# A change to a kernel

A Trainium2 kernel in Tile. Each change is traced through the code before it is run; then its result is given, and at the end why.

## The inputs

From the reference program:

~~~python
D_MODEL = 1024
BATCH = 1
SEQ = 1024
DEPTH = 2
DEC_BATCH = 8
DEC_SEQ = 1
PAST_LEN = 512
PAGE_SIZE = 128
H_A = 4
DH_A = 64
H_B = 4
DK_B = 128
DV_B = 128
H_C = 8
DH_C = 64
H_D = 4
DK_D = 64
DV_D = 128
D_FF = 4 * D_MODEL
NUM_BUCKETS = 32
MAX_DISTANCE = 128
Q_BLOCK = 128
CHUNK = 64
EPS = 1e-6
NEG = -1e30
N_EVEN = (DEPTH + 1) // 2
N_ODD = DEPTH // 2
W_A = H_A * 2 * DH_A
W_B = H_B * DV_B
W_C = H_C * DH_C
W_D = H_D * DV_D
SPLIT_EVEN = (W_A, W_A, W_A, H_B * DK_B, H_B * DK_B, W_B, W_B)
SPLIT_ODD = (W_C, W_C, W_C, H_C, H_D * DK_D, H_D * DK_D, W_D, H_D, H_D, W_D)
D_IN_EVEN = sum(SPLIT_EVEN)
D_IN_ODD = sum(SPLIT_ODD)
kernel_name = 'hybrid_diffattn_hgrn2_fox_mlstm_step'
_first_inputs = setup_inputs
_narrow_inputs = setup_inputs
~~~

The reference program's inputs, by name, type and shape:

~~~text
x_prompt: float32 [1, 1024, 1024]
x_sample: float32 [8, 1, 1024]
cache_k_a: float32 [1, 40, 128, 4, 128]
cache_v_a: float32 [1, 40, 128, 4, 128]
state_s_b: float32 [1, 8, 4, 128, 128]
cache_k_c: float32 [1, 40, 128, 8, 64]
cache_v_c: float32 [1, 40, 128, 8, 64]
cache_logf_c: float32 [1, 40, 128, 8]
state_c_d: float32 [1, 8, 4, 64, 128]
state_n_d: float32 [1, 8, 4, 64]
state_m_d: float32 [1, 8, 4]
page_table: int32 [8, 4]
norm_mix: float32 [2, 1024]
w_in_even: float32 [1, 1024, 3584]
lambda_q1: float32 [1, 64]
lambda_k1: float32 [1, 64]
lambda_q2: float32 [1, 64]
lambda_k2: float32 [1, 64]
subln_a: float32 [1, 128]
rel_bias: float32 [32, 4]
lb_param: float32 [3, 512]
gnorm_b: float32 [1, 128]
w_out_even: float32 [1, 1024, 1024]
w_in_odd: float32 [1, 1024, 3088]
b_f_c: float32 [1, 8]
b_i_d: float32 [1, 4]
b_f_d: float32 [1, 4]
gnorm_d: float32 [1, 128]
w_out_odd: float32 [1, 1024, 1024]
norm_mlp: float32 [2, 1024]
w_up: float32 [2, 1024, 4096]
w_down: float32 [2, 4096, 1024]
norm_final: float32 [1024]
~~~

## The kernel

This version passes the check below. Parts that the changes do not touch are left out, as marked.

~~~python
import math
from contextlib import ExitStack
import numpy as np
import concourse.bass as bass
import concourse.tile as tile
from concourse import mybir
from concourse._compat import with_exitstack
F32 = mybir.dt.float32
F32R = mybir.dt.float32r
BF16 = mybir.dt.bfloat16
I32 = mybir.dt.int32
AF = mybir.ActivationFunctionType
# ... lines 13 to 17 left out
T = NP + NS
TB = 344
NTB = T // TB
KC = D // 128
# ... lines 22 to 29 left out
LAG = 2
# ... lines 31 to 34 left out
class Tags:
    def __init__(self, pools, tags):
        self.pools, self.where = pools, {t: p for p, ts in zip(pools, tags) for t in ts.split()}
    def tile(self, shape, dt, name, tag=None, **kw):
        pool = self.where.get(tag or name, self.pools[-1])
        return pool.tile(shape, dt, name=name, tag=tag or name, **kw)
class Step:
    def __init__(self, tc, ctx, I, O):
        self.tc, self.nc, self.I, self.O = tc, tc.nc, I, O
# ... lines 44 to 48 left out
        self.wl = ent(tc.tile_pool(name="wl", bufs=2))
        self.A = ent(tc.tile_pool(name="A", bufs=1))
        self.dr = ent(tc.tile_pool(name="dr", bufs=1, space=bass.MemoryType.DRAM))
        cp = self.cp
        self.ident = cp.tile([128, 128], F32, name="ident")
        nc.sync.dma_start(self.ident[:], I["c_ident"])
        self.ones = cp.tile([128, 128], F32, name="ones")
        nc.gpsimd.memset(self.ones[:], 1.0)
        self.col = cp.tile([128, NCOL], F32, name="col")
        nc.sync.dma_start(self.col[:], I["cols"])
        self.eps = cp.tile([128, 1], F32, name="eps")
        nc.gpsimd.memset(self.eps[:], EPS)
        self.idb = cp.tile([128, 128], BF16, name="idb")
        nc.vector.tensor_copy(self.idb[:], self.ident[:])
        self.tri = cp.tile([128, 128], BF16, name="tri")
        self.rb = cp.tile([128, T], F32, name="rb")
        self.xs = self.dr.tile([128, KC, T], F32, name="xs")
        self.os = [self.dr.tile([8, 128, T], F32, name=f"os{i}") for i in range(2)]
    def pool(self, st, name, bufs=1, psum=False):
        kw = dict(space=bass.MemoryType.PSUM) if psum else {}
        return st.enter_context(self.tc.tile_pool(name=name, bufs=bufs, reuse_waits="tile", **kw))
    def pools(self, st, name, *tags):
        return Tags([self.pool(st, f"{name}{i}") for i in range(len(tags) + 1)], tags)
    def wsplit(self, src, kk, m=128, parts=None):
        nc = self.nc
        r = self.wr.tile([128, 8, 128], F32, name="wr")
        h, l = parts or (self.wh.tile([128, 8, 128], F32R, name="wh"), self.wl.tile([128, 8, 128], F32R, name="wl"))
        nc.sync.dma_start(r[:, :kk, :m], src)
        nc.scalar.activation(h[:, :kk, :m], r[:, :kk, :m], AF.Copy)
        nc.gpsimd.tensor_tensor(l[:, :kk, :m], r[:, :kk, :m], raw(h[:, :kk, :m]), op=ALU.subtract)
        return h, l
    def mm3(self, out, h, l, ah, al, ks, sl, m=128):
        nc = self.nc
        n, last = 0, 3 * len(ks) - 1
        for k in ks:
            for w, a in ((h, ah[k]), (h, al[k]), (l, ah[k])):
                nc.tensor.matmul(out, lhsT=w[:, k, :m], rhs=a[:, sl], start=(n == 0), stop=(n == last))
                n += 1
    def project(self, ps, src, evict, m=128, w=None):
        h, l = w or self.wsplit(src, KC, m)
        for tb in range(NTB):
            sl = slice(tb * TB, (tb + 1) * TB)
            pt = ps.tile([128, 512], F32, name="acc", tag="acc")
            self.mm3(pt[:m, :TB], h, l, self.xh, self.xl, range(KC), sl, m)
            evict(pt[:m, :TB], sl)
            yield
    def project_rms(self, ps, src, evict, rms, w=None):
        h, l = w or self.wsplit(src, KC)
        pts = []
        for tb in range(NTB):
            pts.append(ps.tile([128, 512], F32, name="acc", tag="acc"))
            self.mm3(pts[tb][:, :TB], h, l, self.xh, self.xl, range(KC), slice(tb * TB, (tb + 1) * TB))
# ... lines 101 to 109 stand in the diff
        nc.sync.dma_start(dst, z[:])
    def now(self, gen):
        for _ in gen:
            pass
    def tick(self, n=1.0):
        for k in ("fill", "back"):
            rate, gens = getattr(self, k)
            credit = self.credit.get(k, 0.0) + rate * n
            while credit >= 1 and gens:
                try:
                    if next(gens[0]) == "wait":
                        break
                    credit -= 1
# ... lines 123 to 131 stand in the diff
        m = dst.shape[0]
        def ev(p, sl):
            if scale is None:
                nc.vector.tensor_tensor(dst[:, sl], p, rb[:m, sl], op=ALU.mult)
            else:
                nc.vector.scalar_tensor_tensor(dst[:, sl], p, scale, rb[:m, sl], op0=ALU.mult, op1=ALU.mult)
        return ev
    def gain(self, x, n, gcol, hi, lo):
        nc = self.nc
        g = self.col[:, gcol + n:gcol + n + 1]
        for sl in [slice(tb * TB, (tb + 1) * TB) for tb in range(NTB)] if n == KC - 1 else [slice(0, T)]:
            nc.scalar.activation(hi[:, sl], x[:, sl], AF.Copy, scale=g)
            nc.vector.scalar_tensor_tensor(lo[:, sl], x[:, sl], g, raw(hi[:, sl]), op0=ALU.mult, op1=ALU.subtract)
    def sumsq(self, pool, x, n, tags=(("sq", 1), ("ld", 2))):
        nc = self.nc
        if n == 0:
            self.sq = pool.tile([128, T], F32, name="sq", tag=tags[0][0], bufs=tags[0][1])
            nc.scalar.activation(self.sq[:], x, AF.Square)
        else:
            t = pool.tile([128, T], F32, name="sqt", tag=tags[1][0], bufs=tags[1][1])
            nc.scalar.activation(t[:], x, AF.Square)
            nc.vector.tensor_tensor(self.sq[:], self.sq[:], t[:], op=ALU.add)
    def rms(self, pool, ps, sq=None, t0=0, n=T):
        nc = self.nc
        sq = self.sq if sq is None else sq
        full, rest = divmod(n, 128)
        pt = ps.tile([128, 512], F32, name="acc", tag="acc")
        for c in range(full + 1):
            w = min(128, n - 128 * c)
            nc.tensor.matmul(pt[:w, c:c + 1], lhsT=sq[:, 128 * c:128 * c + w], rhs=self.ones[:, 0:1], start=True, stop=True)
        v = pool.tile([128, 9], F32, name="rv", tag="rv")
        nc.gpsimd.memset(v[:], 1.0)
        for w, cs in ((128, slice(0, full)), (rest, slice(full, full + 1))):
            nc.vector.tensor_scalar(v[:w, cs], pt[:w, cs], 1.0 / D, EPS, op0=ALU.mult, op1=ALU.add)
        h = pool.tile([128, 9], F32, name="rp", tag="rp")
        nc.gpsimd.memset(h[:], -0.5)
        nc.gpsimd.tensor_tensor(v[:, :full + 1], v[:, :full + 1], h[:, :full + 1], op=ALU.pow)
        for g in range(0, full + 1, 4):
            pt = ps.tile([128, 512], F32, name="acc", tag="acc")
            for j, c in enumerate(range(g, min(g + 4, full + 1))):
                w = min(128, n - 128 * c)
                d = pool.tile([128, 128], F32, name="rd", tag="rd", bufs=2)
                nc.vector.tensor_scalar(d[:, :w], self.ident[:, :w], v[:, c:c + 1], None, op0=ALU.mult)
                nc.tensor.matmul(pt[:, 128 * j:128 * j + w], lhsT=self.ones[:], rhs=d[:, :w], start=True, stop=True)
            w = min(512, n - 128 * g)
            nc.scalar.copy(self.rb[:, t0 + 128 * g:t0 + 128 * g + w], pt[:, :w])
    def head_norm(self, sm, po, pm, dst, gcol, gate, n, eps=None, thr=None):
        nc = self.nc
        sq = sm.tile([128, 512], F32, name="hsq", tag="hsq")
        nc.scalar.activation(sq[:, :n], po, AF.Square)
        ms = pm.tile([128, 512], F32, name="hms", tag="m")
        nc.tensor.matmul(ms[:, :n], lhsT=self.ones[:], rhs=sq[:, :n], start=True, stop=True)
        rs = sm.tile([128, 512], F32, name="hrs", tag="hrs")
        nc.scalar.activation(rs[:, :n], ms[:, :n], AF.Ln, scale=1.0 / 128, bias=self.eps[:] if eps is None else eps)
        nc.scalar.activation(rs[:, :n], rs[:, :n], AF.Exp, scale=-0.5)
        if thr is not None:
            nc.vector.scalar_tensor_tensor(rs[:, :n], ms[:, :n], thr, rs[:, :n], op0=ALU.is_le, op1=ALU.mult)
        if gate is None:
            nc.vector.scalar_tensor_tensor(dst, po, gcol, rs[:, :n], op0=ALU.mult, op1=ALU.mult)
        else:
            nc.vector.scalar_tensor_tensor(rs[:, :n], po, gcol, rs[:, :n], op0=ALU.mult, op1=ALU.mult)
            nc.gpsimd.tensor_tensor(dst, rs[:, :n], gate, op=ALU.mult)
    def hgrn_gates(self, ph, ps, pr, first):
        nc, I = self.nc, self.I
# ... lines 196 to 209 left out
        for h in range(4):
            z = ph.tile([128, T], F32, name="z", tag="z", bufs=2)
            if h:
                self.now(self.project(ps, I["w_in_e"][16 + h], self.scaled(z)))
            else:
                self.project_rms(ps, None, self.scaled(z), lambda: self.rms(ph, pr), w=first)
# ... lines 216 to 219 left out
        for h in range(4):
            z = ph.tile([128, T], F32, name="z", tag="z", bufs=2)
            self.now(self.project(ps, I["w_in_e"][24 + h], self.scaled(z)))
# ... lines 223 to 232 left out
    def hgrn_unit(self, h, u, ph, ps):
        nc, I, O = self.nc, self.I, self.O
# ... lines 235 to 238 left out
        f, q, it = t512("hf", 4), t512("hq", 6), t512("hi", 2)
        nc.sync.dma_start(f[:], self.fS[h, :, us])
        nc.sync.dma_start(q[:], self.qbS[h, :, us])
        nc.sync.dma_start(it[:], self.ibS[h, :, us])
        k = t512("hk", 5)
        nc.scalar.activation(k[:], f[:], AF.Copy, scale=-1.0, bias=1.0)
        yield
        ir = ph.tile([128, nch, 128], F32, name="hir", tag="hir", bufs=6)
        pt = ps.tile([128, 512], F32, name="pm", tag="m")
# ... lines 248 to 250 left out
        AT = ph.tile([128, nch, 128], F32, name="hA", tag="hA", bufs=6)
        pt = ps.tile([128, 512], F32, name="pm", tag="m")
# ... lines 253 to 257 left out
        yield
        pe, pes = f[:], ph.tile([128, N], F32, name="hpe", tag="hpe", bufs=5)
        used = 0
        for li, hh in enumerate(LEVELS):
            nb = N // (2 * hh)
            v = lambda ap: ap.rearrange("p (n t) -> p n t", t=2 * hh)
            Q, K = v(q[:]), v(k[:])
            pt = ps.tile([128, 512], F32, name="pm", tag="m")
            for c in range(nch):
                n0 = c * 64 // hh
                nc.tensor.matmul(pt[:, 64 * c:64 * c + 64].rearrange("p (n t) -> p n t", t=hh), lhsT=k[:, 128 * c:128 * c + 128],
                                 rhs=Q[:, n0:n0 + 64 // hh, hh:], start=True, stop=True)
            dst = AT[:].rearrange("p c (n t) -> p c n t", t=2 * hh)[:, :, :, hh:]
            msk = self.lmask[:, li, :].rearrange("p (n t) -> p n t", t=hh).unsqueeze(1).to_broadcast([128, nch, 64 // hh, hh])
            nc.vector.copy_predicated(dst, msk, pt[:, :64 * nch].rearrange("p (c n t) -> p c n t", c=nch, t=hh))
            p2 = pe.rearrange("p (n r) -> p n r", r=2)
            nc.vector.tensor_tensor(Q[:, :, hh:], Q[:, :, hh:], p2[:, :, 0:1].to_broadcast([128, nb, hh]), op=ALU.mult)
            nc.gpsimd.tensor_tensor(K[:, :, :hh], K[:, :, :hh], p2[:, :, 1:2].to_broadcast([128, nb, hh]), op=ALU.mult)
            nxt = pes[:, used:used + nb]
            nc.vector.tensor_tensor(nxt, p2[:, :, 0], p2[:, :, 1], op=ALU.mult)
            pe, used = nxt, used + nb
            yield
        kr = ph.tile([128, nch, 128], F32, name="hkr", tag="hkr", bufs=2)
        pt = ps.tile([128, 512], F32, name="pm", tag="m")
        for c in range(nch):
            nc.tensor.transpose(pt[:, 128 * c:128 * c + 128], k[:, 128 * c:128 * c + 128], self.ident[:])
        nc.scalar.copy(kr[:].rearrange("p c t -> p (c t)"), pt[:])
        gt = t512("hg", 2)
        nc.sync.dma_start(gt[:], self.gS[h, :, us])
        yield
        S = ph.tile([128, nch - 1, 128], F32, name="hS", tag="hS", bufs=3)
        end = ph.tile([128, 128], F32, name="hE", tag="hE", bufs=4)
        pt = ps.tile([128, 512], F32, name="pm", tag="m")
        for c in range(nch):
            nc.tensor.matmul(pt[:, 128 * c:128 * c + 128], lhsT=kr[:, c, :], rhs=ir[:, c, :], start=True, stop=True)
        prev = [self.hS[h][:] if u else None] + [S[:, c, :] for c in range(nch - 1)] + [end[:]]
        for c in range(nch):
            if prev[c] is None:
                nc.vector.tensor_copy(prev[1], pt[:, 0:128])
            else:
                nc.vector.scalar_tensor_tensor(prev[c + 1], prev[c], pe[:, c:c + 1], pt[:, 128 * c:128 * c + 128], op0=ALU.mult, op1=ALU.add)
        self.hS[h] = end
        if u:
            nc.sync.dma_start(O["psb"][h], end[:])
        yield
        po = ps.tile([128, 512], F32, name="pm", tag="m")
        for c in range(nch):
            o = po[:, 128 * c:128 * c + 128]
            nc.tensor.matmul(o, lhsT=ir[:, c, :], rhs=AT[:, c, :], start=True, stop=prev[c] is None)
            if prev[c] is not None:
                nc.tensor.matmul(o, lhsT=prev[c], rhs=q[:, 128 * c:128 * c + 128], start=False, stop=True)
        ot = ph.tile([128, 512], F32, name="ho", tag="ho", bufs=2)
# ... lines 310 to 319 stand in the diff
                    next(g)
                except StopIteration:
                    live.remove(g)
                self.tick()
            step += 1
    def hgrn_sample(self, ph, ps):
        nc, I, O = self.nc, self.I, self.O
        for t, src in ((self.qb_s, self.qbS), (self.ib_s, self.ibS), (self.fb_s, self.fS), (self.gb_s, self.gS)):
            nc.sync.dma_start(t[:].rearrange("p (h b) -> p h b", b=NS), src[:, :, NP:].rearrange("h p b -> p h b"))
        pt = ps.tile([128, 512], F32, name="pm", tag="m")
        nc.tensor.transpose(pt[:32, :128], self.ib_s[:], self.ident[:])
        ri = ph.tile([32, 128], F32, name="ri", tag="row32", bufs=2)
        nc.scalar.copy(ri[:], pt[:32, :128])
        irow = self.dr.tile([4, 8, 128], F32, name="irow")
        nc.sync.dma_start(irow[:].rearrange("h b v -> (h b) v"), ri[:])
        ks = ph.tile([128, 32], F32, name="hks", tag="hks")
        nc.vector.tensor_scalar(ks[:], self.fb_s[:], -1.0, 1.0, op0=ALU.mult, op1=ALU.add)
# ... lines 337 to 343 stand in the diff
            bc = lambda t: hb(t[:])[:, :, b:b + 1].to_broadcast([128, 4, 128])
            nc.gpsimd.tensor_tensor(S[:], S[:], bc(self.fb_s), op=ALU.mult)
            nc.gpsimd.tensor_tensor(ib[:], ib[:], bc(ks), op=ALU.mult)
            nc.vector.tensor_tensor(S[:], S[:], ib[:], op=ALU.add)
            nc.sync.dma_start(O["ssb"][b].rearrange("h k v -> k h v"), S[:])
            for h in range(4):
                j = 8 * h + b
                nc.tensor.matmul(po[:, j:j + 1], lhsT=S[:, h, :], rhs=self.qb_s[:, j:j + 1], start=True, stop=True)
            yield
        ot = ph.tile([128, 32], F32, name="dO", tag="dO", bufs=2)
        self.head_norm(ph, po[:, :32], ps, ot[:], self.col[:, C_GB:C_GB + 1], self.gb_s[:], 32)
        nc.sync.dma_start(self.os[0][4:8][:, :, NP:].rearrange("h p b -> p h b"), hb(ot[:]))
    def diff_project(self, pool, ps, j):
# ... lines 357 to 365 stand in the diff
        nc.sync.dma_start(lam[:], I["lam"].unsqueeze(0).to_broadcast([128, 2, 2, 64]))
        nc.vector.tensor_tensor(lam[:, :, 0, :], lam[:, :, 0, :], lam[:, :, 1, :], op=ALU.mult)
        lc = self.cp.tile([128, 8], F32, name="lamc")
        nc.vector.tensor_reduce(lc[:, 0:2], lam[:, :, 0, :], axis=AX.X, op=ALU.add)
        nc.scalar.activation(lc[:, 0:2], lc[:, 0:2], AF.Exp, bias=self.zero[:])
        nc.vector.tensor_tensor(lc[:, 0:1], lc[:, 0:1], lc[:, 1:2], op=ALU.subtract)
        nc.vector.tensor_scalar(lc[:, 0:1], lc[:, 0:1], LAM_INIT, None, op0=ALU.add)
        nc.vector.tensor_scalar(lc[:, 1:2], lc[:, 0:1], -1.0, 1.0, op0=ALU.mult, op1=ALU.max)
        nc.vector.tensor_tensor(lc[:, 1:2], lc[:, 1:2], lc[:, 0:1], op=ALU.max)
        nc.vector.reciprocal(lc[:, 2:3], lc[:, 1:2])
        nc.vector.scalar_tensor_tensor(lc[:, 3:4], lc[:, 0:1], -1.0, lc[:, 2:3], op0=ALU.mult, op1=ALU.mult)
        nc.vector.tensor_scalar(lc[:, 4:5], lc[:, 2:3], lc[:, 2:3], EPS, op0=ALU.mult, op1=ALU.mult)
        nc.vector.tensor_scalar(lc[:, 4:5], lc[:, 4:5], LN_MIN, None, op0=ALU.max)
        nc.vector.tensor_scalar(lc[:, 5:6], lc[:, 2:3], lc[:, 2:3], FMAX, op0=ALU.mult, op1=ALU.mult)
        nc.vector.tensor_scalar(lc[:, 6:7], self.col[:, C_SUB:C_SUB + 1], 1.0 - LAM_INIT, None, op0=ALU.mult)
        self.lc = lc
        tab = ph.tile([32, 4], F32, name="tab")
        nc.sync.dma_start(tab[:], I["rel_bias"])
        oh = ph.tile([32, 384], F32, name="oh", tag="dk", bufs=3)
        nc.sync.dma_start(oh[:], I["c_oh"])
        self.tab = tab
        bd = self.dr.tile([4, 128, 384], F32, name="bd")
        self.bias = ph.tile([128, 4, 256], F32, name="bias")
        for h in range(4):
            tb = ph.tile([32, 128], F32, name="tb", tag="dq", bufs=2)
            nc.gpsimd.tensor_copy(tb[:], tab[:, h:h + 1].to_broadcast([32, 128]))
            pt = ps.tile([128, 512], F32, name="pm", tag="m")
            nc.tensor.matmul(pt[:, :384], lhsT=tb[:], rhs=oh[:], start=True, stop=True)
            bt = ph.tile([128, 384], F32, name="bt", tag="dk", bufs=3)
            nc.scalar.copy(bt[:, :256], pt[:, :256])
            nc.gpsimd.memset(bt[:, 256:], -NEG)
            nc.sync.dma_start(bd[h], bt[:])
            f = bd[h].rearrange("p w -> (p w)")
            nc.sync.dma_start(self.bias[:, h, :], f[127:127 + 383 * 128].rearrange("(p w) -> p w", w=383)[:, :256])
    def qk_parts(self, hd, q, k, K2, m=0, fox=None, Q2=None):
        nc = self.nc
        qd = hd.tile([128, NP], F32, name="qd", tag="ld", bufs=2)
        kd = hd.tile([128, NP], F32, name="kd", tag="ld", bufs=2)
        for t, s in ((qd, q), (kd, k)):
            nc.sync.dma_start(t[0:64, :], s)
            nc.sync.dma_start(t[64:128, :], s)
        Q1 = hd.tile([128, NP], F32R, name="Q1", tag="Q1", bufs=2)
        K1 = hd.tile([128, NP], F32R, name="K1", tag="K1", bufs=2)
        nc.scalar.activation(Q1[:], qd[:], AF.Copy, scale=-0.125)
        nc.scalar.activation(K1[:], kd[:], AF.Copy)
        hi, lo = slice(64 * m, 64 * m + 64), slice(64 - 64 * m, 128 - 64 * m)
        nc.gpsimd.tensor_tensor(K2[hi, :], kd[hi, :], raw(K1[hi, :]), op=ALU.subtract)
        if fox is None:
            q2, k2 = Q1[hi], K2[hi]
        else:
            nc.scalar.activation(Q2[0:64, :], qd[0:64, :], AF.Copy, scale=-0.125)
            nc.sync.dma_start(raw(K2[64:66, :]), fox)
# ... lines 418 to 420 left out
    def scores(self, S, parts, i, mask=False):
# ... lines 422 to 425 left out
        for n0 in range(0, L, 512):
            cs = slice(n0, min(n0 + 512, L))
            nc.tensor.matmul(S[:, cs], lhsT=Q1[:, qs], rhs=K1[:, cs], start=True, stop=False)
            if mask and cs.stop == L:
                nc.tensor.matmul(S[:, L - 128:L], lhsT=self.idb[:], rhs=self.tri[:], start=False, stop=False)
            nc.tensor.matmul(S[:, cs], lhsT=q2[:, qs], rhs=k2[:, cs], start=False, stop=True)
        return L
    def softmax(self, sm, S, L, e, st):
        nc = self.nc
        nc.vector.tensor_reduce(st[:, 0:1], S[:, :L], axis=AX.X, op=ALU.max)
        nc.vector.tensor_scalar(st[:, 0:1], st[:, 0:1], -0.125, None, op0=ALU.mult)
        nc.scalar.activation(e[:, :L], S[:, :L], AF.Exp, bias=st[:, 0:1], scale=0.125, accum_out=st[:, 1:2])
    def soft_neg(self, S, L, e, st, bias=None):
        nc = self.nc
        w = 0 if bias is None else bias.shape[1]
        if L > w:
            nc.vector.tensor_reduce(st[:, 0:1], S[:, :L - w], axis=AX.X, op=ALU.min)
        if w:
            nc.vector.tensor_tensor_reduce(out=S[:, L - w:L], in0=S[:, L - w:L], in1=bias, op0=ALU.add, op1=ALU.min, scale=1.0,
                                           scalar=st[:, 0:1] if L > w else -NEG, accum_out=st[:, 0:1])
        nc.scalar.activation(e[:, :L], S[:, :L], AF.Exp, bias=st[:, 0:1], scale=-1.0, accum_out=st[:, 1:2])
    def split_t(self, hd, pt, n):
        nc = self.nc
        ph = hd.tile([128, 512], F32R, name="Ph", tag="Ph", bufs=2)
# ... lines 450 to 453 left out
    def prob_t(self, hd, ps, P, g, j):
        nc = self.nc
        pt = ps.tile([128, 512], F32, name="pm", tag="m")
# ... lines 457 to 480 left out
    def diff_values(self, h, hd, ps):
        nc = self.nc
        vt = hd.tile([128, NP], F32, name="vt", tag="ld", bufs=2)
# ... lines 484 to 486 left out
        for c0 in (0, 4):
            pt = ps.tile([128, 512], F32, name="pm", tag="m")
# ... lines 489 to 494 left out
    def diff_head(self, h, hd, ps, pS, parts, nxt):
        nc = self.nc
        after = None
        for g in range(4):
# ... lines 499 to 501 left out
            for i in (2 * g, 2 * g + 1):
                st = hd.tile([128, 2, 2], F32, name="st", tag="st", bufs=4)
                es = []
                for m in range(2):
                    S = pS.tile([128, NP], F32, name="S", tag="S")
                    L = self.scores(S, parts[m], i)
                    w = min(L, 256)
                    e = hd.tile([128, NP], F32, name="e", tag="e", bufs=5)
                    self.soft_neg(S, L, e, st[:, m, :], self.bias[:, h, 256 - w:])
# ... lines 511 to 517 left out
                nc.scalar.activation(es[1][:, :L], es[1][:, :L], AF.Copy, scale=rl[:, 1:2])
# ... lines 519 to 532 left out
        nc, I = self.nc, self.I
# ... lines 534 to 536 left out
    def gather(self, dst, pool, b, j):
# ... lines 538 to 540 left out
        if self.last_gather is None:
# ... lines 542 to 545 left out
        self.last_gather = nc.sync.dma_start(dst, pool[bass.ds(page, 1), :, :].rearrange("o p f -> (o p) f")).ins
    def rows_to_dram(self, ph, ps, src, name):
        nc = self.nc
        pt = ps.tile([128, 512], F32, name="pm", tag="m")
        nc.tensor.transpose(pt[:32, :128], src, self.ident[:])
# ... lines 551 to 555 left out
    def page_scores(self, ph, cache, qrow, sc):
        nc = self.nc
        for b in range(NS):
            qb = ph.tile([128, 512], F32, name="dq", tag="dq", bufs=2)
            nc.sync.dma_start(qb[:].rearrange("p (h d) -> p h d", h=4), qrow(b))
            for j in range(PAGES):
                kt = ph.tile([128, 512], F32, name="dk", tag="dk", bufs=3)
# ... lines 563 to 565 left out
                yield
    def page_values(self, ph, cache, pB, ov):
        nc = self.nc
        for b in range(NS):
            for j in range(PAGES):
# ... lines 571 to 573 left out
                vt = ph.tile([128, 512], F32, name="dk", tag="dk", bufs=3)
# ... lines 575 to 579 left out
                yield
    def diff_sample(self, ph, ps, pS):
        nc, I, O = self.nc, self.I, self.O
# ... lines 583 to 585 left out
        yield from self.page_scores(ph, I["cache_k_a"], lambda b: qd[b].unsqueeze(0).to_broadcast([128, 4, 128]),
# ... lines 587 to 595 left out
        ohd = ph.tile([32, 513], F32, name="ohd", tag="dk", bufs=3)
        nc.sync.dma_start(ohd[:], I["c_ohd"])
        S = pS.tile([128, NP], F32, name="S", tag="S")
        nc.tensor.matmul(S[:64, 0:512], lhsT=t2, rhs=ohd[:, 0:512], start=True, stop=False)
        for j in range(PAGES):
            nc.tensor.matmul(S[:64, 128 * j:128 * j + 128], lhsT=sc[:, j, :], rhs=self.ident[:], start=False, stop=(j == PAGES - 1))
        nc.tensor.matmul(S[:64, 512:513], lhsT=t2, rhs=ohd[:, 512:513], start=True, stop=False)
        nc.tensor.matmul(S[:64, 512:513], lhsT=pr[:], rhs=self.ones[:, 0:1], start=False, stop=True)
        e = ph.tile([64, 513], F32, name="de", tag="dk", bufs=3)
        st = ph.tile([64, 2], F32, name="dst", tag="dst")
        self.softmax(ph, S[:64], 513, e, st)
# ... lines 607 to 610 left out
        p2 = ph.tile([32, 513], F32, name="dp", tag="dk", bufs=3)
# ... lines 612 to 621 left out
        yield from self.page_values(ph, I["cache_v_a"], pB, lambda j, b: o4[:, j, :, b])
        o = self.sample_out(ph, ov, pself[:].to_broadcast([128, 32]), self.va_s)
        po = ps.tile([128, 512], F32, name="pm", tag="m")
# ... lines 625 to 642 left out
        nc, I, O = self.nc, self.I, self.O
# ... lines 644 to 682 left out
    def fox_project(self, pool, ps, j):
        i, h = divmod(j, 4)
        return self.project_to(pool, ps, self.I["w_in_o"][j], (self.qS, self.O["kc"], self.O["vc"])[i][128 * h:128 * h + 128],
                               keep=(self.qc_s, self.kc_s, self.vc_s)[i][:, 8 * h:8 * h + 8])
    def mlstm_project(self, pool, ps, j):
        return self.project_to(pool, ps, self.I["w_in_o"][j], self.mS[j - 12], scale=0.125 if j in (14, 15) else None)
    def mlstm_rows(self, ph, ps, ig, lf):
        nc, I, O = self.nc, self.I, self.O
# ... lines 691 to 698 left out
        nc.vector.tensor_tensor_scan(b[:], self.smask[:4, :], lf[:, :NP], 0.0, op0=ALU.mult, op1=ALU.add)
# ... lines 700 to 713 left out
        pt = ps.tile([128, 512], F32, name="acc", tag="acc")
# ... lines 715 to 720 left out
        nc.scalar.activation(em[:], p3[:, :, 32:36], AF.Exp, scale=-1.0)
# ... lines 722 to 738 left out
    def mlstm_prompt(self, ph, ps, rows, qkv):
        nc, I, O = self.nc, self.I, self.O
# ... lines 741 to 747 left out
        for i in range(2):
            for c0 in (0, 4):
                cs = slice(128 * c0, 128 * c0 + 512)
                pt = ps.tile([128, 512], F32, name="pm", tag="m")
# ... lines 752 to 755 left out
        self.staggered([self.mlstm_chunk(c, ph, ps, rows, A, qw, wc, q, k, v) for c in range(NCH)], 3)
        for i in range(2):
            nc.sync.dma_start(O["pcd"][:, i, :], self.mC[NCH - 1][:, i, :])
    def mlstm_chunk(self, c, ph, ps, rows, A, qw, wc, q, k, v):
# ... lines 760 to 766 left out
        pw = ps.tile([128, 512], F32, name="pm", tag="m")
# ... lines 768 to 773 left out
        yield
        pv = ps.tile([128, 512], F32, name="pm", tag="m")
# ... lines 776 to 780 left out
        pk = ps.tile([128, 512], F32, name="pm", tag="m")
# ... lines 782 to 785 left out
        yield
        P = ph.tile([128, 4, 128], F32, name="mP", tag="mP", bufs=4)
        for r in range(2):
            pq = ps.tile([128, 512], F32, name="pm", tag="m")
# ... lines 790 to 793 left out
        yield
        C = self.mC[c - 1] if c else None
        pc = ps.tile([128, 512], F32, name="pm", tag="m")
# ... lines 797 to 806 left out
        yield
        pn = [ps.tile([128, 512], F32, name="pm", tag="m") for _ in range(2)]
# ... lines 809 to 814 left out
        st = ph.tile([128, 4, 4], F32, name="mst", tag="mst", bufs=4)
# ... lines 816 to 824 left out
        yield
# ... lines 826 to 829 left out
        nc.scalar.activation(rr, rr, AF.Exp, scale=-0.5)
# ... lines 831 to 834 left out
        yield
        pt = ps.tile([128, 512], F32, name="pm", tag="m")
# ... lines 837 to 841 left out
    def mlstm_sample(self, ph, ps, qkv):
        nc, I, O = self.nc, self.I, self.O
# ... lines 844 to 855 left out
        pt = ps.tile([128, 512], F32, name="pm", tag="m")
# ... lines 857 to 874 left out
        po = [ps.tile([128, 512], F32, name="pm", tag="m") for _ in range(2)]
        for b in range(NS):
# ... lines 877 to 890 left out
            yield
# ... lines 892 to 901 left out
        p2 = ps.tile([128, 512], F32, name="pm", tag="m")
# ... lines 903 to 912 left out
    def fox_values(self, i, hd, ps):
        nc = self.nc
        vt = hd.tile([128, NP], F32, name="vt", tag="ld", bufs=2)
        nc.sync.dma_start(vt[:], self.O["vc"][128 * i:128 * i + 128, :NP])
        VV = [hd.tile([128, NCH, 128], F32R, name=f"VV{r}", tag="VV", bufs=3) for r in range(2)]
        for c0 in (0, 4):
            pt = ps.tile([128, 512], F32, name="pm", tag="m")
# ... lines 920 to 927 left out
    def fox_head(self, h, hd, ps, pS, parts, VV, nxt):
        nc = self.nc
        i, r = divmod(h, 2)
        for g in range(4):
# ... lines 932 to 936 left out
            for qi in (2 * g, 2 * g + 1):
                st = hd.tile([128, 2], F32, name="st", tag="st", bufs=4)
                S = pS.tile([128, NP], F32, name="S", tag="S")
                L = self.scores(S, parts, qi, mask=True)
                e = hd.tile([128, NP], F32, name="e", tag="e", bufs=4)
                self.soft_neg(S, L, e, st)
                self.tick(L / NP)
                nc.vector.reciprocal(st[:, 1:2], st[:, 1:2])
                if r:
                    nc.scalar.activation(e[:, :L], e[:, :L], AF.Copy, scale=st[:, 1:2])
# ... lines 947 to 963 left out
    def fox_sample(self, ph, ps, pS):
        nc, I, O = self.nc, self.I, self.O
# ... lines 966 to 968 left out
        yield from self.page_scores(ph, I["cache_k_c"], lambda b: qd[b].unsqueeze(0).to_broadcast([128, 4, 128]), lambda j, b: s4[:, j, :, b])
# ... lines 970 to 988 left out
        S = pS.tile([128, NP], F32, name="S", tag="S")
        nc.tensor.matmul(S[:64, 0:512], lhsT=lfe[:].rearrange("p h b -> p (h b)"), rhs=k8[:8, :], start=True, stop=False)
        for j in range(1, PAGES):
            nc.tensor.matmul(S[:64, 0:128 * j], lhsT=lg[:, j, :], rhs=k8[:, 0:128 * j], start=False, stop=False)
        for j in range(PAGES):
            js = slice(128 * j, 128 * j + 128)
            nc.tensor.matmul(S[:64, js], lhsT=lg[:, j, :], rhs=sfx[:], start=False, stop=False)
            nc.tensor.matmul(S[:64, js], lhsT=sc[:, j, :], rhs=self.ident[:], start=False, stop=(j == PAGES - 1))
        nc.tensor.matmul(S[:64, 512:513], lhsT=pr[:], rhs=self.ones[:, 0:1], start=True, stop=True)
        e = ph.tile([64, 513], F32, name="de", tag="dk", bufs=3)
        st = ph.tile([64, 2], F32, name="dst", tag="dst")
        self.softmax(ph, S[:64], 513, e, st)
# ... lines 1001 to 1012 left out
        yield from self.page_values(ph, I["cache_v_c"], pB, lambda j, b: o4[:, j, :, b])
# ... lines 1014 to 1016 left out
    def load_parts(self, pool, src, hi, lo, tag="ld", bufs=2):
        nc = self.nc
        t = pool.tile([128, T], F32, name="ol", tag=tag, bufs=bufs)
        t = t[:, :src.shape[1]]
        nc.sync.dma_start(t, src)
        nc.scalar.activation(hi, t, AF.Copy)
        nc.vector.tensor_tensor(lo, t, raw(hi), op=ALU.subtract)
    def out_part(self, ps, w, oh, ol, blocks, xsrc=None, done=None):
        nc = self.nc
        for n in range(KC):
            if xsrc is not None:
# ... lines 1028 to 1030 left out
            for o, t0, m in blocks:
                x = self.x[n][:, t0:t0 + m]
                pt = ps.tile([128, 512], F32, name="acc", tag="acc")
                self.mm3(pt[:, :m], h, l, oh, ol, range(4), slice(o, o + m))
                nc.vector.tensor_tensor(x, pt[:, :m], x, op=ALU.add)
                yield
            if done is not None:
                done(n)
    def mlp(self, layer, mp, ps, pr, xl):
        nc, I, O = self.nc, self.I, self.O
        self.xl = xl
        last = layer == 1
        for cc in range(8):
            uh, ul = [], []
            for n in range(4):
# ... lines 1046 to 1053 left out
                for tb in range(NTB):
                    sl = slice(tb * TB, (tb + 1) * TB)
                    pt = ps.tile([128, 512], F32, name="acc", tag="acc")
# ... lines 1057 to 1072 left out
            for n in range(KC):
# ... lines 1074 to 1076 left out
                for tb in range(NTB):
                    sl = slice(tb * TB, (tb + 1) * TB)
                    pt = ps.tile([128, 512], F32, name="acc", tag="acc")
# ... lines 1080 to 1090 left out
    def finish(self, mp, ps, pr, uh, ul, wd):
        nc, I, O = self.nc, self.I, self.O
        for n in range(4, KC):
            wd.append(self.down_parts(mp, n, f"xl{n}", 1))
        for tb in range(NTB):
            sl = slice(tb * TB, (tb + 1) * TB)
            sq = mp.tile([128, TB], F32, name="fsq", tag="t", bufs=3)
            for n in range(KC):
                pt = ps.tile([128, 512], F32, name="acc", tag="acc")
# ... lines 1100 to 1116 left out
    def out_a(self, layer, hd, ps, xsrc, tag=()):
        oh = [self.A.tile([128, T], F32R, name=f"oh{k}", tag=f"A{k}") for k in range(4)]
        ol = [self.A.tile([128, T], F32R, name=f"ol{k}", tag=f"A{4 + k}") for k in range(4)]
        for k in range(4):
            self.load_parts(hd, self.os[layer][k], oh[k][:], ol[k][:], *tag)
        self.x = [None] * KC
        self.half_done = 0
        yield from self.out_part(ps, self.I["w_out"][layer, 0], oh, ol, [(tb * TB, tb * TB, TB) for tb in range(NTB)], xsrc=xsrc)
    def out_b(self, layer, hd, ps, tag=()):
        while self.half_done < 4:
            yield "wait"
        o = [self.A.tile([128, 2, 512], F32R, name=f"ob{k}", tag=f"A{k}") for k in range(4)]
        for k in range(4):
            self.load_parts(hd, self.os[layer][4 + k][:, :512], o[k][:, 0, :], o[k][:, 1, :], *tag)
        yield from self.out_part(ps, self.I["w_out"][layer, 1], [t[:, 0, :] for t in o], [t[:, 1, :] for t in o], [(0, 0, 512)])
    def mix_end(self, layer, mp, ps):
        xh, xl = [], []
        def done(n):
            xh.append(self.A.tile([128, T], F32R, name=f"xh{n}", tag=f"A{n}"))
            xl.append(mp.tile([128, T], F32R, name=f"xl{n}", tag=f"xl{n}"))
            self.gain(self.x[n][:], n, C_MLP + 8 * layer, xh[n], xl[n])
            self.sumsq(mp, self.x[n][:], n)
        n = T - 512
        oh = [mp.tile([128, T], F32R, name="uh", tag="uh", bufs=5) for _ in range(4)]
        ol = [mp.tile([128, T], F32R, name="ul", tag="ul", bufs=5) for _ in range(4)]
        for k in range(4):
            self.load_parts(mp, self.os[layer][4 + k][:, 512:], oh[k][:, :n], ol[k][:, :n])
        self.now(self.out_part(ps, self.I["w_out"][layer, 1], oh, ol, [(0, 512, n // 2), (n // 2, 512 + n // 2, n // 2)], done=done))
        self.xh = xh
        return xl
    def run(self, stop=None):
        nc, I, O = self.nc, self.I, self.O
        self.load_pages()
        self.qS = self.dr.tile([512, T], F32, name="qS")
        names = "qb_s ib_s fb_s gb_s qa_s ka_s va_s qc_s kc_s vc_s".split()
        for n in names:
            setattr(self, n, self.cp.tile([128, 32], F32, name=n))
        tri = self.cp.tile([128, 128], F32, name="trif")
        nc.sync.dma_start(tri[:], I["c_tri"])
        nc.vector.tensor_copy(self.tri[:], tri[:])
        for n in ("qbS", "ibS"):
            setattr(self, n, self.dr.tile([4, 128, T], F32, name=n))
        self.mS = self.dr.tile([8, 128, T], F32, name="mS")
        self.credit = {}
        with ExitStack() as st:
            ph, acc, pr = self.pools(st, "ph0", "lv hb hqe"), self.pool(st, "acc0", 6, True), self.pool(st, "rms", 2, True)
            self.xh, self.xl = [], []
            first = self.wsplit(I["w_in_e"][16], KC)
            for n in range(KC):
                x = ph.tile([128, T], F32, name="x0", tag="lv", bufs=4)
                nc.sync.dma_start(x[:], I["x"][:, n, :])
                self.xh.append(self.A.tile([128, T], F32R, name=f"xh{n}", tag=f"A{n}"))
                self.xl.append(self.A.tile([128, T], F32R, name=f"xl{n}", tag=f"A{8 + n}"))
                self.gain(x[:], n, C_MIX, self.xh[n], self.xl[n])
                self.sumsq(ph, x[:], n, (("hb", 2), ("hqe", 2)))
            self.hgrn_gates(ph, acc, pr, first)
            for j in (0, 4, 8):
                self.now(self.diff_project(ph, acc, j))
        with ExitStack() as st:
            pS, pm, acc = self.pool(st, "pS1", 2, True), self.pool(st, "pm1", 2, True), self.pool(st, "acc1", 1, True)
            hd = self.pools(st, "hd0", "z ld dp dk dq row32 sc ov pr tr pse oso dst", "Q1 K1 K2 bias st rl")
            self.diff_consts(hd, pm)
            qkv = [self.diff_project(hd, acc, j) for h in (1, 2, 3) for j in (h, 4 + h, 8 + h)]
            self.fill, self.back = (3.2, qkv), (0, [])
# ... lines 1181 to 1187 stand in the diff
            for h in range(4):
                parts = self.diff_head(h, hd, pm, pS, parts, lambda: nxt(h + 1))
            self.drain("fill")
# ... lines 1191 to 1204 stand in the diff
            mp, ps, pr = self.pools(st, "mp0", " ".join(f"xl{n}" for n in range(KC)), "uh ul ld"), self.pool(st, "acc2", 6, True), self.pool(st, "rms0", 2, True)
            xl = self.mix_end(0, mp, ps)
            self.mlp(0, mp, ps, pr, xl)
        with ExitStack() as st:
            ph, acc, pr = self.pool(st, "ph1"), self.pool(st, "acc3", 6, True), self.pool(st, "rms2", 2, True)
            self.rec_consts(ph)
            ig, lf = self.odd_gates(ph, acc, pr)
            for j in (0, 4, 8):
                self.now(self.fox_project(ph, acc, j))
            rows = self.mlstm_rows(ph, acc, ig, lf)
        with ExitStack() as st:
            pS, pm, acc = self.pool(st, "pS4", 2, True), self.pool(st, "pm4", 2, True), self.pool(st, "acc4", 1, True)
            hd = self.pools(st, "hd1", "z ld dp dk dq row32 sc lg sfx ov pr lfe pse oso dst lgg", "Q1 K1 K2 Q20 Q21 st")
            qkv = [self.fox_project(hd, acc, j) for h in (1, 2, 3) for j in (h, 4 + h, 8 + h)]
            self.fill, self.back = (3.2, qkv), (0, [])
            self.Q2 = [hd.tile([128, NP], F32R, name=f"Q2{r}") for r in range(2)]
            for r in range(2):
                nc.gpsimd.memset(raw(self.Q2[r][64:66, :]), 1.0)
            def nxt(h):
                if h == 2:
                    self.drain("fill")
                    self.fill = (24 / 26, [self.mlstm_project(hd, acc, j) for j in range(12, 20)])
                    self.back = (66 / 24, [self.fox_sample(hd, pm, pS)])
                return self.fox_parts(h, hd) if h < 8 else None
            parts, VV = self.fox_parts(0, hd), None
            for h in range(8):
                parts, VV = self.fox_head(h, hd, pm, pS, parts, VV, lambda: nxt(h + 1))
            self.drain("fill")
            self.drain("back")
        with ExitStack() as st:
            pm, acc = self.pool(st, "pm7", 6, True), self.pool(st, "acc7", 2, True)
            ph = self.pools(st, "ph3", "sel triT triTf mq0 mq1 mk0 mk1 mA mwi", "qw0 qw1 wc mvt mW mvr mkw mP")
            tf = ph.tile([128, 128], F32, name="triTf")
            nc.sync.dma_start(tf[:], I["c_triT"])
            self.triT = ph.tile([128, 512], BF16, name="triT")
            nc.vector.tensor_copy(self.triT[:].rearrange("p (h t) -> p h t", h=4), tf[:].unsqueeze(1).to_broadcast([128, 4, 128]))
            qkv = self.mlstm_load(ph)
            self.fill = (32 / 54, [self.out_a(1, ph, acc, self.xs), self.out_b(1, ph, acc)])
            self.back = (10 / 48, [self.mlstm_sample(ph, pm, qkv)])
            self.mlstm_prompt(ph, pm, rows, qkv)
            self.drain("fill")
            self.drain("back")
        with ExitStack() as st:
            mp, ps, pr = self.pools(st, "mp1", " ".join(f"xl{n}" for n in range(KC)), "uh ul ld"), self.pool(st, "acc5", 6, True), self.pool(st, "rms1", 2, True)
            xl = self.mix_end(1, mp, ps)
            self.mlp(1, mp, ps, pr, xl)
    def rec_consts(self, ph):
        nc = self.nc
        self.smask = ph.tile([128, NP], BF16, name="smask")
        nc.gpsimd.memset(self.smask[:], 1.0)
        nc.gpsimd.memset(self.smask[:].rearrange("p (c t) -> p c t", t=128)[:, :, 0:1], 0.0)
# ... lines 1256 to 1291 left out
def _arrays(i):
# ... lines 1293 to 1295 left out
    a["w_in_e"] = _pack(i["w_in_even"][0], 128)
# ... lines 1297 to 1341 left out
def kernel(**inputs):
    import concourse.bacc as _bacc
    from concourse.bass_utils import run_bass_kernel_spmd as _run
    arrays = _arrays({k: np.asarray(v) for k, v in inputs.items()})
    nc = _bacc.Bacc("TRN2", target_bir_lowering=False, num_devices=1)
    I = {k: nc.dram_tensor(f"in_{k}", v.shape, mybir.dt.from_np(v.dtype), kind="ExternalInput").ap() for k, v in arrays.items()}
# ... lines 1348 to 1352 left out
~~~

## The check

Each version is built for the chip and then run in the instruction-level simulator with its race detector on. The run must end, and the outputs must be finite and agree with the reference within bounds. A version can fail by a data race, a semaphore race, a deadlock, NaN or inf, wrong values, a read of memory that it has not written, or a refusal by the build. The simulator fills memory that was never written with NaN and refuses most reads of bytes that still belong to an earlier tile. Tile gives a tile its slot at its first write; tiles of one tag take their slots in the order in which the code first writes them, while other ready work may be reordered; a deadlock over slots is found when the kernel is built.

## Change 1, to the kernel above

~~~diff
--- before.py
+++ after.py
@@ -101,9 +101,9 @@
         rms()
         for tb in range(NTB):
             evict(pts[tb][:, :TB], slice(tb * TB, (tb + 1) * TB))
-    def project_to(self, pool, ps, src, dst, scale=None, keep=None, done=None):
-        nc = self.nc
-        z = pool.tile([128, T], F32, name="z", tag="z", bufs=2)
+    def project_to(self, pool, ps, src, dst, scale=None, keep=None, tag="z"):
+        nc = self.nc
+        z = pool.tile([128, T], F32, name="z", tag=tag, bufs=2)
         yield from self.project(ps, src, self.scaled(z, scale))
         if keep is not None:
             nc.gpsimd.tensor_copy(keep, z[:, NP:])
@@ -123,9 +123,9 @@
                 except StopIteration:
                     gens.pop(0)
             self.credit[k] = credit if gens else 0.0
-    def drain(self, k, upto=None):
+    def drain(self, k, upto="all"):
         gens = getattr(self, k)[1]
-        while gens and (upto is None or upto in gens):
+        while gens and (upto == "all" or upto in gens):
             self.now(gens.pop(0))
     def scaled(self, dst, scale=None):
         nc, rb = self.nc, self.rb
@@ -310,10 +310,11 @@
         self.head_norm(ph, po[:], ps, ot[:], self.col[:, C_GB:C_GB + 1], gt[:], 512)
         nc.sync.dma_start(self.os[0][4 + h][:, us], ot[:])
         self.half_done += u == 0
-    def staggered(self, units, lag):
+    def staggered(self, units, lag, needs=None):
         live, step = [], 0
         while units or live:
             if units and step % lag == 0:
+                self.drain("fill", (needs or {}).get(step // lag))
                 live.append(units.pop(0))
             for g in list(live):
                 try:
@@ -337,7 +338,7 @@
         po = ps.tile([128, 512], F32, name="pm", tag="m")
         hb = lambda ap: ap.rearrange("p (h b) -> p h b", b=8)
         for b in range(NS):
-            S = ph.tile([128, 4, 128], F32, name="dS", tag="dk", bufs=3)
+            S = ph.tile([128, 4, 128], F32, name="dS", tag="dk", bufs=2)
             nc.sync.dma_start(S[:], I["state_s_b"][b].rearrange("h k v -> k h v"))
             ib = ph.tile([128, 4, 128], F32, name="dI", tag="dq", bufs=2)
             nc.sync.dma_start(ib[:], irow[:, b, :].unsqueeze(0).to_broadcast([128, 4, 128]))
@@ -357,9 +358,9 @@
         i, h = divmod(j, 4)
         return self.project_to(pool, ps, self.I["w_in_e"][j], (self.qS, self.O["ka"], self.O["va"])[i][128 * h:128 * h + 128],
                                keep=(self.qa_s, self.ka_s, self.va_s)[i][:, 8 * h:8 * h + 8])
-    def hgrn_project(self, pool, ps, j):
+    def hgrn_project(self, pool, ps, j, tag="z"):
         i, h = divmod(j - 12, 8)
-        return self.project_to(pool, ps, self.I["w_in_e"][j], (self.qbS, self.ibS)[i][h], scale=None if i else 128 ** -0.5)
+        return self.project_to(pool, ps, self.I["w_in_e"][j], (self.qbS, self.ibS)[i][h], scale=None if i else 128 ** -0.5, tag=tag)
     def diff_consts(self, ph, ps):
         nc, I = self.nc, self.I
         lam = ph.tile([128, 2, 2, 64], F32, name="lam", tag="ho", bufs=2)
@@ -1181,7 +1182,7 @@
             def nxt(h):
                 if h == 1:
                     self.drain("fill")
-                    self.fill = (24 / 26, [self.hgrn_project(hd, acc, j) for g in range(4) for j in (12 + g, 20 + g)])
+                    self.fill = (12 / 26, [self.hgrn_project(hd, acc, j) for g in range(2) for j in (12 + g, 20 + g)])
                     self.back = (66 / 24, [self.diff_sample(hd, pm, pS)])
                 return self.diff_parts(h, hd) if h < 4 else None
             parts = self.diff_parts(0, hd)
@@ -1191,14 +1192,15 @@
             self.drain("back")
         with ExitStack() as st:
             pm, acc = self.pool(st, "pm6", 6, True), self.pool(st, "acc6", 2, True)
-            ph = self.pools(st, "ph2", "hf hq hi hk lmask smask", "hir hpe hA hE hS hkr")
-            self.rec_consts(ph)
+            ph = self.pools(st, "ph2", "hf hq hi hk lmask", "hir hpe hA hE hS hkr")
             self.lmask = ph.tile([128, 7, 64], I32, name="lmask")
             nc.sync.dma_start(self.lmask[:], I["c_lmask"])
-            self.fill = (32 / 96, [self.out_a(0, ph, acc, I["x"], ("ld", 1)), self.out_b(0, ph, acc, ("ld", 1))])
+            late = [self.hgrn_project(ph, acc, j, "ld") for g in (2, 3) for j in (12 + g, 20 + g)]
+            self.fill = (44 / 96, late + [self.out_a(0, ph, acc, I["x"]), self.out_b(0, ph, acc)])
             self.back = (8 / 84, [self.hgrn_sample(ph, pm)])
             self.hS = {}
-            self.staggered([self.hgrn_unit(h, u, ph, pm) for h0 in (0, 2) for u in range(2) for h in (h0, h0 + 1)], LAG)
+            units = [self.hgrn_unit(h, u, ph, pm) for h0 in (0, 2) for u in range(2) for h in (h0, h0 + 1)]
+            self.staggered(units, LAG, {4: late[-1]})
             self.drain("fill")
             self.drain("back")
         with ExitStack() as st:
~~~

### Trace

1. The diff, hunk by hunk.
 - `project_to`: the unused `done` goes, `tag="z"` comes; `z` is [128, 1032] F32, 4128 bytes a partition.
 - `drain`: the default is now `"all"`, and `None` gets another meaning.
 - `staggered`: a `needs` dict, and a drain of "fill" before a unit is launched.
 - `hgrn_sample`: tag "dk" goes from 3 slots to 2.
 - `hgrn_project`: a `tag` argument passed on.
 - Diff phase: its fill now has `range(2)`, so j = 12, 20, 13, 21, at rate 12/26.
 - HGRN phase: `rec_consts` and `smask` dropped; `late` projections for g = 2, 3 under tag "ld"; `out_a`/`out_b` use the default ("ld", 2); fill rate 44/96; `needs` is `{4: late[-1]}`.

2. `drain`. Plain `drain("fill")` loops while `gens` is non-empty, as before. `drain("fill", None)` evaluates `None == "all"`, which is false, then `None in gens`, false for a list of generators, so nothing is drained. `mlstm_prompt` passes no `needs`; `(needs or {}).get(...)` gives `None`. With `late[-1]` the loop pops and runs generators until that object is out of the list. If `tick` has already popped it, nothing happens. Closed.

3. Which unit needs which head? `units` in order is (h,u) = (0,0), (1,0), (0,1), (1,1), (2,0), (3,0), (2,1), (3,1). Unit 4 is launched at step 8, where `step // lag` is 4 with `LAG = 2`. The drain then writes qbS and ibS of heads 2 and 3 before the first `next` of unit (2,0). Units 0 to 3 read heads 0 and 1, written in the diff phase and finished by its `self.drain("fill")`. The prompt units are covered.

4. Do the late projections still find their inputs? They read `self.xh`, `self.xl` in tags A0 to A15 and `self.rb`. `out_a` claims A0 to A7 for `oh`, `ol`, but its body runs only once it reaches the front of the fill list, and it stands after all of `late`. `rb` is rewritten by `rms`, which no printed line of this phase calls. Closed by the list order `late + [self.out_a(...), self.out_b(...)]`.

5. `half_done`. `out_a` sets `self.half_done = 0` when it starts, and units add `u == 0` at their end. Can a unit end before `out_a` starts, so that its count is lost and `out_b` waits for ever? A unit has 11 printed yields with seven levels (`lmask` is [128, 7, 64]), so 12 `next` calls, agreeing with 96 = 8·12. Unit 0 ends at step 11. Ticks per step are 1, 1, 2, 2, 3, 3, 4, 4 for steps 0 to 7, 20 in all. The drain at step 8 empties `late`. From zero credit, 20 ticks give a fill credit of 20·44/96 = 9.17 with 9 spent; at most two more ticks bring it past 1 and `out_a` starts in step 8. That is before step 11, so all four counts survive. Closed.

6. Who else reads qbS and ibS? `hgrn_sample` does:
 `for t, src in ((self.qb_s, self.qbS), (self.ib_s, self.ibS), ...)`
 `nc.sync.dma_start(t[:]..., src[:, :, NP:].rearrange("h p b -> p h b"))`.
 The slice takes all four heads, columns 1024 to 1031. These loads come before its first yield, so its first `next` emits them. When is that?

7. `self.back = (8 / 84, [self.hgrn_sample(ph, pm)])`. From zero credit, 10 ticks give 0.952 and 11 give 1.048, so `hgrn_sample` starts at tick 11 at the latest; leftover credit would only bring it forward. Cumulative ticks are 1, 2, 4, 6, 9, 12, so tick 11 falls in step 5, before the step-8 drain.

8. How far is `late` at tick 11? `tick` serves "fill" first. Each late projection yields NTB = 1032/344 = 3 times, and its store `nc.sync.dma_start(dst, z[:])` runs on the following `next`, which raises StopIteration and costs no credit. Eleven ticks give 11·44/96 = 5.04, so five yields: three of j=14, two of j=22. A carried credit below 1 could make it six. Only j=14 (qbS head 2) is certainly stored. ibS head 2 (j=22), qbS head 3 (j=15) and ibS head 3 (j=23) have not been issued; the last needs twelve yields and one more `next`.

9. Does anything else write those bytes earlier? The diff-phase fill is now `range(2)`, heads 0 and 1 only. `hgrn_project` is the only printed writer of `qbS` and `ibS`; `fS` and `gS` come from elsewhere. Both are DRAM tiles from the bufs=1 pool "dr", created in `run`. Can Tile hold the load back for the later store? It follows dependencies from the order in which the code traces accesses: here the read comes first, so the later store waits for the load. The `needs` entry guards unit 4 and not the back generator. The load therefore reads never-written DRAM for heads 2 and 3.

10. What follows the load: `nc.tensor.transpose(pt[:32, :128], self.ib_s[:], self.ident[:])` consumes the bad columns, then `irow`, the state outputs `O["ssb"]` and the sample columns of `os[0]`. NaN would spread from the unwritten read, which is the earlier event.

11. Remaining places. `ld` with 2 slots is shared by `z` and `load_parts`, all declared with bufs 2 and released in order. Space: "ld" grows by one 4128-byte slot, while one dk slot (2048 bytes) and bf16 `smask` (2048 bytes) go, 32 bytes net; the total cannot be formed since tags are left out. "dk" with 2 slots holds one `dS` per trip; the next trip but one waits for a release. Whether `hgrn_unit` uses something from the dropped `rec_consts` lies in left-out lines; `smask` has its printed use in `mlstm_rows`, whose phase still calls `rec_consts`.

12. Weighing: steps 2 to 5 close. Steps 6 to 9 give a fault fixed by trace order, met on every schedule: `hgrn_sample` loads qbS head 3 and ibS heads 2 and 3 before anything has written them. NaN in the outputs would be its consequence. The forecast is a read of never-written memory.

Verdict before the run: it reads memory that it has not written, or goes out of bounds (chance of passing: 4 in 100).

### Result

The version produced NaN or inf.

~~~text
NonfiniteError: ibS_104 has 2048 nan elements, 50%
~~~

## Trying a fix

Steps 6 to 9 found it. The message's ibS_104 is the `ibS` load at `src[:, :, NP:]`: 4·128·8 = 4096 elements, and the 2048 NaN ones are heads 2 and 3 (j=22, 23). The back generator has to wait for `late[-1]`, as unit 4 does.

~~~diff
--- before.py
+++ after.py
@@ -324,5 +324,7 @@
                 self.tick()
             step += 1
-    def hgrn_sample(self, ph, ps):
+    def hgrn_sample(self, ph, ps, after):
+        while after in self.fill[1]:
+            yield "wait"
         nc, I, O = self.nc, self.I, self.O
         for t, src in ((self.qb_s, self.qbS), (self.ib_s, self.ibS), (self.fb_s, self.fS), (self.gb_s, self.gS)):
@@ -1198,5 +1200,5 @@
             late = [self.hgrn_project(ph, acc, j, "ld") for g in (2, 3) for j in (12 + g, 20 + g)]
             self.fill = (44 / 96, late + [self.out_a(0, ph, acc, I["x"]), self.out_b(0, ph, acc)])
-            self.back = (8 / 84, [self.hgrn_sample(ph, pm)])
+            self.back = (8 / 84, [self.hgrn_sample(ph, pm, late[-1])])
             self.hS = {}
             units = [self.hgrn_unit(h, u, ph, pm) for h0 in (0, 2) for u in range(2) for h in (h0, h0 + 1)]
~~~

The loads are now traced after every late store, so Tile orders them. `late[-1]` leaves the list by step 8, and "fill" is drained before "back", so the wait ends. By tick 21 the back credit is 2.0, so two trips run together; 96 ticks still give nine calls. No tile is added. The remaining risk is a slot order for "m", "dk" or "dq" changed by the later start, or a fault hidden until now; both seem small. Chance of passing: 91 in 100.

The patched version passed the check.

The run confirms that the added wait cures the fault in this check; the patched version was not run on a chip. It singles out neither `qbS` nor the two trips together that the forecast counts. Given up is the overlap of the sampler with the units between tick 11 and the drain at step 8; the late fill stays. A wrapper at the `self.back` line could hold the same wait.

## Why change 1 failed

The deciding rule comes from how Tile works: dependencies follow traced order, so a store traced after a load cannot feed it. Before the change every head was written in the diff phase, and its `self.drain("fill")` ran before this phase. A chip would be harmed as well: the load would take whatever that DRAM held (not run).

The trace in hindsight. Steps 6 to 9 hold, and steps 7 and 8 decided the case: the sampler at tick 11 against five fill yields. Step 12 forecast the read of never-written memory as the reported event and NaN as its consequence; the check reported NaN in `ibS` itself, not in an output, since the simulator fills never-written memory with NaN.

The result does not settle `qbS` head 3, which step 8 also finds unwritten; the patched version places that load after the late stores too. Step 11 left the space total and the use of `rec_consts` in `hgrn_unit` open on left-out lines; the patched version passed with both as the change made them.

To carry over. When producers are moved later into a paced generator list, trace every reader of their buffers, including a background generator that slices all heads, and check that each is emitted after the stores of all the bytes that it reads, not only the reader that the new guard protects.
